# Conv phase: the LayerNorm mean's channel sum moves from per-chunk TensorE matmuls to accumulating DMAs on the gpsimd queue

A Trainium2 kernel in raw Bass, reviewed for correctness before it was run.

## The reference

~~~python
import math
import jax
import jax.numpy as jnp
from jax import lax
import numpy as np
D_MODEL = 1024
BATCH = 1
SEQ = 1024
DEPTH = 1
DEC_BATCH = 8
DEC_SEQ = 8
PAST_LEN = 1024
PAGE_SIZE = 128
N_HEADS = 16
HEAD_DIM = 64
N_KV_HEADS = 4
GQA_GROUP = N_HEADS // N_KV_HEADS
WINDOW = 128
ATTN_BLOCK = WINDOW
Q_DIM = N_HEADS * HEAD_DIM
KV_DIM = N_KV_HEADS * HEAD_DIM
N_BUCKETS = 32
MAX_EXACT = N_BUCKETS // 2
MAX_DISTANCE = 128
D_CONV = D_MODEL
CONV_WIDTH = 31
N_GROUPS = 4
EXPERTS_PER_GROUP = 8
N_EXPERTS = N_GROUPS * EXPERTS_PER_GROUP
TOP_K = 2
D_EXPERT = 256
MOE_BLOCK = 128
EPS = 1e-6
IN_DIM = 2 * D_CONV + Q_DIM + 2 * KV_DIM + 2 * D_MODEL
SPLITS = [D_CONV, 2 * D_CONV, 2 * D_CONV + Q_DIM, 2 * D_CONV + Q_DIM + KV_DIM,
          2 * D_CONV + Q_DIM + 2 * KV_DIM, 2 * D_CONV + Q_DIM + 2 * KV_DIM + D_MODEL]
kernel_name = "hybrid_conformer_swa_hmoe_step"
def rmsnorm(x, g):
    xf = x.astype(jnp.float32)
    y = xf * lax.rsqrt(jnp.mean(xf * xf, axis=-1, keepdims=True) + EPS)
    return (y * g.astype(jnp.float32)).astype(x.dtype)
def layernorm(x, g, b):
    xf = x.astype(jnp.float32)
    xc = xf - jnp.mean(xf, axis=-1, keepdims=True)
    var = jnp.mean(xc * xc, axis=-1, keepdims=True)
    y = xc * lax.rsqrt(var + EPS) * g.astype(jnp.float32) + b.astype(jnp.float32)
    return y.astype(x.dtype)
def t5_bucket(dist):
    n = jnp.maximum(dist, 0)
    nf = jnp.maximum(n, 1).astype(jnp.float32)
    large = MAX_EXACT + (jnp.log(nf / MAX_EXACT) / math.log(MAX_DISTANCE / MAX_EXACT)
                         * (N_BUCKETS - MAX_EXACT)).astype(jnp.int32)
    return jnp.where(n < MAX_EXACT, n, jnp.minimum(large, N_BUCKETS - 1))
def project(xn, w_in, q_norm_g, k_norm_g):
    lead = xn.shape[:-1]
    h = xn @ w_in
    a, b, q, k, v, ga, gb = jnp.split(h, SPLITS, axis=-1)
    glu = a * jax.nn.sigmoid(b)
    q = rmsnorm(q.reshape(lead + (N_KV_HEADS, GQA_GROUP, HEAD_DIM)), q_norm_g)
    k = rmsnorm(k.reshape(lead + (N_KV_HEADS, HEAD_DIM)), k_norm_g)
    v = v.reshape(lead + (N_KV_HEADS, HEAD_DIM))
    return glu, q, k, v, ga, gb
def conv_branch(glu_hist, w_dw, b_dw, conv_ln_g, conv_ln_b, w_conv_out, b_conv_out):
    y = lax.conv_general_dilated(glu_hist, w_dw[:, None, :], window_strides=(1,), padding='VALID',
                                 dimension_numbers=('NWC', 'WIO', 'NWC'),
                                 feature_group_count=D_CONV) + b_dw
    y = jax.nn.silu(layernorm(y, conv_ln_g, conv_ln_b))
    return y @ w_conv_out + b_conv_out
def window_attention(q, k, v, q_pos, k_pos, rel_bias, attn_sinks):
    s = jnp.einsum('...qkgd,...skd->...qskg', q, k).astype(jnp.float32) * (HEAD_DIM ** -0.5)
    dist = q_pos[..., :, None] - k_pos[..., None, :]
    valid = (dist >= 0) & (dist < WINDOW) & (k_pos[..., None, :] >= 0)
    bias = rel_bias.reshape(N_BUCKETS, N_KV_HEADS, GQA_GROUP)[t5_bucket(dist)].astype(jnp.float32)
    s = jnp.where(valid[..., None, None], s + bias, -jnp.inf)
    sink = jnp.broadcast_to(attn_sinks.reshape(N_KV_HEADS, GQA_GROUP).astype(jnp.float32),
                            s.shape[:-3] + (1,) + s.shape[-2:])
    p = jax.nn.softmax(jnp.concatenate([s, sink], axis=-3), axis=-3)[..., :-1, :, :]
    return jnp.einsum('...qskg,...skd->...qkgd', p.astype(v.dtype), v)
def hier_moe(xn, w_grp, b_grp, w_router, b_router, w_gate, w_up, w_down):
    t = xn.shape[0]
    g_logits = (xn @ w_grp).astype(jnp.float32) + b_grp.astype(jnp.float32)
    grp = jnp.argmax(g_logits, axis=-1)
    p_grp = jnp.take_along_axis(jax.nn.softmax(g_logits, axis=-1), grp[:, None], axis=-1)
    e_logits = ((xn @ w_router).astype(jnp.float32) + b_router.astype(jnp.float32)).reshape(
        t, N_GROUPS, EXPERTS_PER_GROUP)
    e_logits = jnp.take_along_axis(e_logits, grp[:, None, None], axis=1)[:, 0]
    top_p, top_i = lax.top_k(jax.nn.softmax(e_logits, axis=-1), TOP_K)
    weights = p_grp * top_p / jnp.sum(top_p, axis=-1, keepdims=True)
    eid = grp[:, None].astype(jnp.int32) * EXPERTS_PER_GROUP + top_i.astype(jnp.int32)
    n_pairs = t * TOP_K
    e_flat = eid.reshape(n_pairs)
    order = jnp.argsort(e_flat).astype(jnp.int32)
    e_sorted = e_flat[order]
    counts = jnp.bincount(e_flat, length=N_EXPERTS).astype(jnp.int32)
    starts = jnp.cumsum(counts) - counts
    pcounts = (counts + MOE_BLOCK - 1) // MOE_BLOCK * MOE_BLOCK
    pends = jnp.cumsum(pcounts)
    pstarts = pends - pcounts
    dest = pstarts[e_sorted] + jnp.arange(n_pairs, dtype=jnp.int32) - starts[e_sorted]
    n_blocks = -(-(n_pairs + N_EXPERTS * (MOE_BLOCK - 1)) // MOE_BLOCK)
    rows = n_blocks * MOE_BLOCK
    tok_buf = jnp.zeros((rows,), jnp.int32).at[dest].set(order // TOP_K)
    w_buf = jnp.zeros((rows,), jnp.float32).at[dest].set(weights.reshape(n_pairs)[order])
    blk_start = jnp.arange(n_blocks, dtype=jnp.int32) * MOE_BLOCK
    blk_expert = jnp.minimum(jnp.sum(blk_start[:, None] >= pends[None, :], axis=1), N_EXPERTS - 1)
    xb = xn[tok_buf].reshape(n_blocks, MOE_BLOCK, D_MODEL)
    def expert_block(args):
        xblk, e = args
        hid = jax.nn.silu(xblk @ w_gate[e]) * (xblk @ w_up[e])
        return hid @ w_down[e]
    yb = lax.map(expert_block, (xb, blk_expert)).reshape(rows, D_MODEL)
    return jnp.zeros_like(xn).at[tok_buf].add(yb * w_buf[:, None].astype(yb.dtype))
def finish_layer(x, conv_out, attn_o, ga, gb, w_attn_out, w_out, norm_ffn_g,
                 w_grp, b_grp, w_router, b_router, w_gate, w_up, w_down):
    bsz, t = x.shape[0], x.shape[1]
    attn_out = attn_o.reshape(bsz, t, Q_DIM) @ w_attn_out
    merged = jax.nn.sigmoid(ga) * conv_out + jax.nn.sigmoid(gb) * attn_out
    h = x + merged @ w_out
    hn = rmsnorm(h, norm_ffn_g).reshape(bsz * t, D_MODEL)
    return h + hier_moe(hn, w_grp, b_grp, w_router, b_router, w_gate, w_up, w_down).reshape(bsz, t, D_MODEL)
def setup_inputs(seed: int = 0) -> dict:
    key = jax.random.key(seed)
    ks = jax.random.split(key, 28)
    def nrm(k, shape, scale):
        return jax.random.normal(k, shape, jnp.float32) * scale
    return {
        "x_prompt": nrm(ks[0], (BATCH, SEQ, D_MODEL), 1.0),
        "x_sample": nrm(ks[1], (DEC_BATCH, DEC_SEQ, D_MODEL), 1.0),
        "state_conv": nrm(ks[2], (DEC_BATCH, CONV_WIDTH - 1, D_CONV), 0.5),
        "cache_k": nrm(ks[3], (DEC_BATCH, WINDOW, N_KV_HEADS, HEAD_DIM), 1.0),
        "cache_v": nrm(ks[4], (DEC_BATCH, WINDOW, N_KV_HEADS, HEAD_DIM), 1.0),
        "norm_attn_g": 1.0 + nrm(ks[5], (D_MODEL,), 0.05),
        "w_in": nrm(ks[6], (D_MODEL, IN_DIM), D_MODEL ** -0.5),
        "q_norm_g": 1.0 + nrm(ks[7], (HEAD_DIM,), 0.05),
        "k_norm_g": 1.0 + nrm(ks[8], (HEAD_DIM,), 0.05),
        "rel_bias": nrm(ks[9], (N_BUCKETS, N_HEADS), 0.5),
        "attn_sinks": nrm(ks[10], (N_HEADS,), 0.5),
        "w_dw": nrm(ks[11], (CONV_WIDTH, D_CONV), CONV_WIDTH ** -0.5),
        "b_dw": nrm(ks[12], (D_CONV,), 0.02),
        "conv_ln_g": 1.0 + nrm(ks[13], (D_CONV,), 0.05),
        "conv_ln_b": nrm(ks[14], (D_CONV,), 0.02),
        "w_conv_out": nrm(ks[15], (D_CONV, D_MODEL), D_CONV ** -0.5),
        "b_conv_out": nrm(ks[16], (D_MODEL,), 0.02),
        "w_attn_out": nrm(ks[17], (Q_DIM, D_MODEL), Q_DIM ** -0.5),
        "w_out": nrm(ks[18], (D_MODEL, D_MODEL), D_MODEL ** -0.5),
        "norm_ffn_g": 1.0 + nrm(ks[19], (D_MODEL,), 0.05),
        "w_grp": nrm(ks[20], (D_MODEL, N_GROUPS), D_MODEL ** -0.5),
        "b_grp": nrm(ks[21], (N_GROUPS,), 0.01),
        "w_router": nrm(ks[22], (D_MODEL, N_EXPERTS), D_MODEL ** -0.5),
        "b_router": nrm(ks[23], (N_EXPERTS,), 0.01),
        "w_gate": nrm(ks[24], (N_EXPERTS, D_MODEL, D_EXPERT), D_MODEL ** -0.5),
        "w_up": nrm(ks[25], (N_EXPERTS, D_MODEL, D_EXPERT), D_MODEL ** -0.5),
        "w_down": nrm(ks[26], (N_EXPERTS, D_EXPERT, D_MODEL), D_EXPERT ** -0.5),
    }
def reference(x_prompt, x_sample, state_conv, cache_k, cache_v, norm_attn_g, w_in, q_norm_g, k_norm_g,
              rel_bias, attn_sinks, w_dw, b_dw, conv_ln_g, conv_ln_b, w_conv_out, b_conv_out,
              w_attn_out, w_out, norm_ffn_g, w_grp, b_grp, w_router, b_router, w_gate, w_up, w_down):
    y_prompt = x_prompt
    y_sample = x_sample
    for _layer in range(DEPTH):
        bsz, t = y_prompt.shape[0], y_prompt.shape[1]
        xn = rmsnorm(y_prompt, norm_attn_g)
        glu, q, k, v, ga, gb = project(xn, w_in, q_norm_g, k_norm_g)
        glu_hist = jnp.concatenate([jnp.zeros((bsz, CONV_WIDTH - 1, D_CONV), glu.dtype), glu], axis=1)
        conv_out = conv_branch(glu_hist, w_dw, b_dw, conv_ln_g, conv_ln_b, w_conv_out, b_conv_out)
        nblk = t // ATTN_BLOCK
        qb = q.reshape(bsz, nblk, ATTN_BLOCK, N_KV_HEADS, GQA_GROUP, HEAD_DIM)
        kb = k.reshape(bsz, nblk, ATTN_BLOCK, N_KV_HEADS, HEAD_DIM)
        vb = v.reshape(bsz, nblk, ATTN_BLOCK, N_KV_HEADS, HEAD_DIM)
        k_band = jnp.concatenate([jnp.concatenate([jnp.zeros_like(kb[:, :1]), kb[:, :-1]], axis=1), kb], axis=2)
        v_band = jnp.concatenate([jnp.concatenate([jnp.zeros_like(vb[:, :1]), vb[:, :-1]], axis=1), vb], axis=2)
        q_pos = jnp.arange(t, dtype=jnp.int32).reshape(nblk, ATTN_BLOCK)
        k_pos = jnp.concatenate([q_pos - ATTN_BLOCK, q_pos], axis=-1)
        o = window_attention(qb, k_band, v_band, q_pos, k_pos, rel_bias, attn_sinks)
        o = o.reshape(bsz, t, N_KV_HEADS, GQA_GROUP, HEAD_DIM)
        y_prompt = finish_layer(y_prompt, conv_out, o, ga, gb, w_attn_out, w_out, norm_ffn_g,
                                w_grp, b_grp, w_router, b_router, w_gate, w_up, w_down)
        state_conv_prompt = glu_hist[:, -(CONV_WIDTH - 1):]
        cache_k_prompt = k[:, -WINDOW:]
        cache_v_prompt = v[:, -WINDOW:]
        xn = rmsnorm(y_sample, norm_attn_g)
        glu, q, k, v, ga, gb = project(xn, w_in, q_norm_g, k_norm_g)
        glu_hist = jnp.concatenate([state_conv.astype(glu.dtype), glu], axis=1)
        conv_out = conv_branch(glu_hist, w_dw, b_dw, conv_ln_g, conv_ln_b, w_conv_out, b_conv_out)
        k_all = jnp.concatenate([cache_k.astype(k.dtype), k], axis=1)
        v_all = jnp.concatenate([cache_v.astype(v.dtype), v], axis=1)
        q_pos = PAST_LEN + jnp.arange(y_sample.shape[1], dtype=jnp.int32)
        k_pos = jnp.concatenate([PAST_LEN - WINDOW + jnp.arange(WINDOW, dtype=jnp.int32), q_pos])
        o = window_attention(q, k_all, v_all, q_pos, k_pos, rel_bias, attn_sinks)
        y_sample = finish_layer(y_sample, conv_out, o, ga, gb, w_attn_out, w_out, norm_ffn_g,
                                w_grp, b_grp, w_router, b_router, w_gate, w_up, w_down)
        state_conv_sample = glu_hist[:, -(CONV_WIDTH - 1):]
        cache_k_sample = k_all[:, -WINDOW:]
        cache_v_sample = v_all[:, -WINDOW:]
    return (y_prompt, y_sample, state_conv_prompt, cache_k_prompt, cache_v_prompt,
            state_conv_sample, cache_k_sample, cache_v_sample)
_drawn_inputs = setup_inputs
def setup_inputs(seed=0):
    import zlib
    import numpy as np
    out = dict(_drawn_inputs(seed))
    spreads = {}
    factors = {'q_norm_g': 2.931,
     'attn_sinks': 7.774,
     'conv_ln_b': 3.376,
     'b_grp': 23.667,
     'b_router': 2.704}
    for name, (base, spread) in spreads.items():
        noise = np.random.default_rng([zlib.crc32(name.encode()), seed]).standard_normal(out[name].shape)
        drawn = base * np.exp(spread * noise) if base else spread * noise
        out[name] = jnp.asarray(drawn.astype(out[name].dtype))
    for name, factor in factors.items():
        out[name] = (out[name] * factor).astype(out[name].dtype)
    return out
~~~

## The kernel before

This version passed the check below.

Parts that the change does not touch are left out, as marked.

~~~python
from contextlib import ExitStack
import numpy as np
import concourse.bass as bass
from concourse import mybir
F32 = mybir.dt.float32
F16 = mybir.dt.float16
I32 = mybir.dt.int32
U32 = mybir.dt.uint32
ALU = mybir.AluOpType
ACT = mybir.ActivationFunctionType
AX = mybir.AxisListType
ds = bass.ds
P = 128
D = 1024
KC = D // P
SEQ = 1024
NSEQ, DSEQ = 8, 8
T = SEQ + NSEQ * DSEQ
NT = SEQ // P
TT = NT + 1
TP = TT * P
THIRD = 364
TM = 3 * THIRD
TS = NSEQ * DSEQ
HS = TS // 2
SU = 8
HD, NH, NKV = 64, 16, 4
GQ = NH // NKV
KVW = NKV * HD
QKVW = D + 2 * KVW
WIN = 128
SW = WIN + HS
NB = 32
RW = 383
COPIES = 32
TAPS = 31
HIST = TAPS - 1
SLEN = HIST + DSEQ
GLU_W = HIST + SEQ + NSEQ * SLEN
COL_A, COL_B, COL_Q, COL_GA, COL_GB = 0, D, 2 * D, 2 * D + QKVW, 3 * D + QKVW
IN_DIM = 4 * D + QKVW
NG, EPG = 4, 8
NE = NG * EPG
DE = 256
BLK = 128
NOV = 16
NBLK = NE + 2 * NOV
NCOL = (T + BLK - 1) // BLK * NE + 1
RP = 8 + NE
EPS = 1e-6
NEG = -1.0e30
S_X, S_W, S_H = 64.0, 128.0, 32.0
UNSCALE = 1.0 / (S_X * S_W)
# ... lines 54 to 63 left out
def attention_phase(nc, sem, g, A):
    with ExitStack() as c:
        def sb(name, shape, dt):
            return c.enter_context(nc.sbuf_tensor(name, shape, dt))
        def ps(name, shape, dt):
            return c.enter_context(nc.psum_tensor(name, shape, dt))
# ... lines 70 to 201 left out
        def _(pool):
# ... lines 203 to 230 left out
            for b4 in range(4):
                for r in range(GQ):
# ... lines 233 to 237 left out
                    pool.dma_start(g.s_nsink[row:row + DSEQ, :],
                                   bass.AP(tensor=A["attn_sinks"].tensor, offset=r,
                                           ap=[[0, DSEQ], [GQ, NKV]]),
                                   allow_slow_non_contiguous=True).then_inc(ssnk_ld, 16)
            with pool.Fori(2, TT) as t:
                root(t)
# ... lines 244 to 246 left out
        def _(act):
            def x_squares(t):
                act.wait_ge(x_ld[t % 4], 16 * (t // 4 + 1))
                if t:
                    act.wait_ge(sum_done, t)
                act.activation(junk, x_in[:, t % 4], ACT.Square, accum_out=x_ss[:, t:t + 1]).then_inc(sum_done, 1)
            def w_cut(k):
                act.wait_ge(w_ld[k % 4], 16 * (k // 4 + 1))
# ... lines 255 to 325 left out
            def turned_p(t, grp, first):
# ... lines 327 to 330 left out
                act.activation(pT_h[:, grp % 2, 0:n], psT[:, 0:n], ACT.Copy, scale=S_X).then_inc(T_high, 1)
            def tile(t, first=False, last=False):
                lo = P if first else 0
                split_qkv(t)
# ... lines 335 to 357 left out
        def _(dve):
# ... lines 359 to 362 left out
            def x_scale(t):
                dve.wait_ge(sum_done, t + 1)
                dve.tensor_scalar(x_ms[:, t:t + 1], x_ss[:, t:t + 1], 1.0 / D, EPS, ALU.mult, ALU.add).then_inc(mean_done, 1)
                dve.wait_ge(rstd_done, t + 1)
# ... lines 367 to 514 left out
        def _(pe):
            pe.wait_ge(cst_ld, 16)
            pe.wait_ge(msk_ld, 16)
            pe.wait_ge(gq_ld, 16)
            pe.matmul(psP[0:NH, 0:RW], rel[:], bucket[:], start=True, stop=True).then_inc(dist_mm, 1)
            def x_turn(t):
                pe.wait_ge(xg_done, t + 1)
# ... lines 522 to 589 left out
            def values(t, grp, first):
# ... lines 591 to 601 left out
                last.then_inc(o_done, 1)
            def tile(t, first=False, last=False):
                turn_qk(t)
                if not last:
# ... lines 606 to 661 left out
def conv_phase(nc, sem, g, A):
    with ExitStack() as c:
        def sb(name, shape, dt):
            return c.enter_context(nc.sbuf_tensor(name, shape, dt))
        W32 = 3
        NP = 5 * KC + 2
# ... lines 668 to 684 left out
        psb = c.enter_context(nc.psum_tensor("c_psb", [P, 3, 512], F32))
        psa = c.enter_context(nc.psum_tensor("c_psa", [P, 3, 512], F32))
        psm = c.enter_context(nc.psum_tensor("c_psm", [P, 2, 512], F32))
        room = g.caT[:].rearrange("p a k n -> p (a k n)")
        room32 = room.bitcast(F32)
        used = [0]
        def take(n):
            used[0] += n
            return room[:, used[0] - n:used[0]]
        def take32(n):
            used[0] += 2 * n
            return room32[:, used[0] // 2 - n:used[0] // 2]
        s_kT_h, s_kT_l = (take(2 * NSEQ * WIN).rearrange("p (m w) -> p m w", w=WIN) for _ in range(2))
        s_v_h, s_v_l = (take(NSEQ * KVW).rearrange("p (b n) -> p b n", b=NSEQ) for _ in range(2))
        s_p = take32(SU * SW).rearrange("p (u n) -> p u n", u=SU)
        s_pT_h, s_pT_l = (take(SU * P).rearrange("p (u n) -> p u n", u=SU) for _ in range(2))
        s_pn_h, s_pn_l = (take(SU * P)[0:HS].rearrange("p (u n) -> p u n", u=SU) for _ in range(2))
        s_on = room32[:, used[0] // 2:used[0] // 2 + SU * HD].rearrange("p (u d) -> p u d", u=SU)
        s_qT_h, s_qT_l = (take(8 * TS).rearrange("p (b m) -> p b m", b=NSEQ) for _ in range(2))
        s_kn_h, s_kn_l = (take(2 * TS).rearrange("p (l n) -> p l n", l=2) for _ in range(2))
        s_vn_h, s_vn_l = (take(2 * KVW)[0:HS].rearrange("p (h n) -> p h n", h=2) for _ in range(2))
        s_st = take32(8 * SU).rearrange("p (a u) -> p a u", a=8)
        ps_q = psm[0:HD].rearrange("p a (b m) -> p a b m", b=NSEQ)
        ps_k = psa[0:HD, 0, 0:NKV * TS].rearrange("p (a l n) -> p a l n", a=2, l=2)
        ps_s = psm[:, :, 0:2 * SW].rearrange("p a (h n) -> p a h n", h=2)
        ps_t = psm[:].rearrange("p a (u n) -> p a u n", u=4)
        ps_n = psm[0:HS].rearrange("p a (u n) -> p a u n", u=4)
        ps_o = psm[:, 0].rearrange("p (u d) -> p u d", u=SU)
        ps_oT = psm[0:HD].rearrange("d a (r n) -> d a r n", r=GQ)
        y_odd = room32[:, 0:SEQ]
        prods = room32[:, SEQ:SEQ + TAPS * TS].rearrange("p (n j) -> p n j", j=TAPS)
        s_q_mm, s_k_mm, s_q_high, s_kn_high, s_kT_high, s_v_high, s_vn_high = (sem("s_" + n) for n in (
            "q_mm", "k_mm", "q_high", "kn_high", "kT_high", "v_high", "vn_high"))
# ... lines 718 to 724 left out
        def sample_oT(buf, r):
            rows = slice((r % 2) * HD, (r % 2 + 1) * HD)
            return buf[rows, :, SEQ:SEQ + TS].rearrange("d (a g e) n -> d a g e n", a=2, e=2)[:, :, :, r // 2]
        def sample_oT_ps(r):
            return ps_oT[:, :, r].rearrange("d a (g n) -> d a g n", g=2)
        w_ld, w_high, w_low = sem("c_w_ld"), sem("c_w_high"), sem("c_w_low")
        taps_ld, vec_ld, hist_ld, hist_st, setup = (
            sem("c_taps"), sem("c_vec"), sem("c_hist"), sem("c_hist_st"), sem("c_setup"))
        hist_ps = sem("c_hist_ps")
        b_mm, a_mm, ga_mm, ex_mm = sem("c_b"), sem("c_a"), sem("c_ga"), sem("c_ex")
        th_done, a_out, glu_done, glu_free = sem("c_th"), sem("c_aout"), sem("c_glu"), sem("c_glu_free")
        tap_done = sem("c_tap")
        ga_out, ga_st, gb_out, v_out, v_st = (
            sem("c_ga_out"), sem("c_ga_st"), sem("c_gb_out"), sem("c_v_out"), sem("c_v_st"))
        mean_mm, cent, sqd, var_mm, v_done, sq_root, r_done = (
            sem("c_mean"), sem("c_cent"), sem("c_sqd"), sem("c_var"), sem("c_var_out"), sem("c_root"), sem("c_r"))
        z_done, zt, zi, u_done, hi_done, lo_done = (
            sem("c_z"), sem("c_zt"), sem("c_zi"), sem("c_u"), sem("c_hi"), sem("c_lo"))
        block = c.enter_context(nc.Block())
        o32 = rstd[:, 0:D]
        gates = region[:, 0:4 * TM].rearrange("p (a i n) -> p a i n", a=2, i=2)
        m_bias = sb("m_bias", [P, KC], F32)
        m_conv = g.f_new[:, 0:2 * THIRD].rearrange("p (a n) -> p a n", a=2)
        m_u = gate[:, 2 * THIRD:3 * THIRD]
        m_sum = gate[:, 0:2 * THIRD].rearrange("p (a n) -> p a n", a=2)
        m_banks = (psm[:, 0, 0:THIRD], psm[:, 1, 0:THIRD], psb[:, 0, 0:THIRD], psb[:, 1, 0:THIRD])
        m_g_ld, m_g_used, m_b_ld = (sem("m_g_ld0"), sem("m_g_ld1")), sem("m_g_used"), sem("m_b_ld")
        m_o_ld, m_o_high, m_o_low = sem("m_o_ld"), sem("m_o_high"), sem("m_o_low")
        m_mm, m_out, m_u_done, m_done, m_hi, m_lo = (
            sem("m_mm"), sem("m_out"), sem("m_u"), sem("m_m"), sem("m_hi"), sem("m_lo"))
        NTAP = TAPS
        even_done, odd_done, prod_done, taps_go = sem("c_even"), sem("c_odd"), sem("c_prod"), sem("c_taps_go")
        def slot(buf, n):
            if isinstance(n, int):
                return buf[:, n % 2]
            return buf[:, ds(n % 2, 1)].rearrange("p a n -> p (a n)")
        def slot32(n):
            if isinstance(n, int):
                return w32[:, n % W32]
            return w32[:, ds(n % W32, 1)].rearrange("p a n -> p (a n)")
        def thirds(buf):
            return buf.rearrange("p (s n) -> p s n", s=3)
        def row(buf, k):
            if isinstance(k, int):
                return buf[:, k, :]
            return buf[:, ds(k, 1), :].rearrange("p a n -> p (a n)")
        @block.sync
        def _(sp):
            sp.dma_start(taps[:], A["tapsT"]).then_inc(taps_ld, 16)
            sp.dma_start(vecs[:], A["conv_vecs"]).then_inc(vec_ld, 16)
            sp.dma_start(A["ck_sample"][:, WIN - DSEQ:WIN, :], g.k_s[0:TS, :]).then_inc(s_knew_st, 16)
            sp.dma_start(A["cv_sample"][:, WIN - DSEQ:WIN, :], g.v_s[0:TS, :]).then_inc(s_vnew_st, 16)
            sp.sem_inc(w_ld, 16 * W32)
            with sp.Fori(W32, NP) as n:
                sp.wait_ge(w_ld, 16 * n)
                sp.wait_ge(w_low, n)
                sp.dma_start(slot32(n), A["w_feat"][ds(n, 1)].rearrange("a p n -> (a p) n")).then_inc(w_ld, 16)
            sp.dma_start(m_bias[:], A["b_conv_outT"]).then_inc(m_b_ld, 16)
            for j in range(KC):
                n = NP + j
                if n < 6 * KC:
                    sp.wait_ge(w_ld, 16 * n)
                    sp.wait_ge(w_low, n)
                    sp.dma_start(slot32(n), A["w_feat"][n]).then_inc(w_ld, 16)
                if j:
                    sp.wait_ge(m_o_low, j)
                else:
                    sp.wait_ge(z_done, KC)
                sp.dma_start(o32, A["w_out"][j * P:(j + 1) * P, :]).then_inc(m_o_ld, 16)
        @block.gpsimd
        def _(pool):
            pool.wait_ge(setup, 1)
            with pool.Fori(0, KC) as k:
                pool.wait_ge(hist_ld, 16 * k)
                pool.wait_ge(glu_free, k + 1)
                pool.wait_ge(hist_st, 16 * k)
                pool.wait_ge(hist_ps, 16 * k)
                pool.dma_start(glu[:, ds(k % 2, 1), HIST + SEQ:].rearrange("p a (b n) -> p (a b) n", b=NSEQ)[:, :, 0:HIST],
                               A["stateT"][ds(k * P, P)]).then_inc(hist_ld, 16)
                pool.wait_ge(glu_done, 2 * k + 2)
                pool.dma_start(A["sc_prompt"][ds(k * P, P), :],
                               glu[:, ds(k % 2, 1), SEQ:SEQ + HIST].rearrange("p a n -> p (a n)")).then_inc(hist_ps, 16)
                pool.dma_start(A["sc_sample"][ds(k * P, P)],
                               glu[:, ds(k % 2, 1), HIST + SEQ:].rearrange("p a (b n) -> p (a b) n", b=NSEQ)
                               [:, :, DSEQ:]).then_inc(hist_st, 16)
            pool.wait_ge(hist_st, 16 * KC)
            pool.wait_ge(hist_ps, 16 * KC)
            pool.wait_ge(s_knew_st, 16)
            pool.wait_ge(s_vnew_st, 16)
            by_chunk = A["gates"].rearrange("(i j) p n -> j p i n", i=2)
            pool.wait_ge(ga_st, 16 * KC)
            pool.wait_ge(u_done, KC)
            for j in range(KC):
                pool.wait_ge(v_st, 16 * (j + 1))
                if j > 1:
                    pool.wait_ge(m_g_used, j - 1)
                pool.dma_start(gates[:, j % 2], by_chunk[j]).then_inc(m_g_ld[j % 2], 16)
        @block.scalar
        def _(act):
            def cut(n, pos):
                act.wait_ge(w_ld, 16 * n + 16)
                act.activation(w_h[:, pos], slot32(n).rearrange("p (k m) -> p k m", k=KC), ACT.Copy,
                               scale=S_W).then_inc(w_high, 1)
            def glu_b(k):
                act.wait_ge(b_mm, k + 1)
                act.wait_ge(glu_done, 2 * k)
                act.activation(thirds(th), psb[:, :, 0:THIRD], ACT.Tanh, scale=0.5 * UNSCALE).then_inc(th_done, 1)
            def glu_a(k):
                act.wait_ge(a_mm, k + 1)
                act.activation(thirds(a_s), psa[:, :, 0:THIRD], ACT.Copy, scale=0.5 * UNSCALE).then_inc(a_out, 1)
            def first_taps(k, p):
                act.wait_ge(glu_done, 2 * k + 1)
                act.wait_ge(even_done, k)
                act.sem_inc(taps_go, 1)
                act.activation(row(y, k)[:, 0:SEQ], glu[:, p, 0:SEQ], ACT.Identity,
                               scale=taps[:, ds(k, 1), 0:1].rearrange("p a b -> p (a b)"),
                               bias=vecs[:, 0, ds(k, 1)]).then_inc(even_done, 1)
                act.wait_ge(tap_done, NTAP * k)
                act.sem_inc(taps_go, 1)
                act.activation(y_odd, glu[:, p, 1:1 + SEQ], ACT.Copy,
                               scale=taps[:, ds(k, 1), 1:2].rearrange("p a b -> p (a b)")).then_inc(odd_done, 1)
            def sample_taps(k, p):
                act.wait_ge(glu_done, 2 * k + 2)
                act.sem_inc(taps_go, 1)
                seqs = glu[:, p, HIST + SEQ:].rearrange("p (b n) -> p b n", b=NSEQ)
                for j in range(TAPS):
                    out = prods[:, :, j].rearrange("p (b i) -> p b i", b=NSEQ)
                    tap = taps[:, ds(k, 1), j:j + 1].rearrange("p a b -> p (a b)")
                    if j == 0:
# ... lines 854 to 857 left out
            def gate_a_leaves(k):
                act.wait_ge(ga_mm, k + 1)
                act.wait_ge(ga_st, 16 * k)
                act.activation(thirds(gate[:]), psb[:, :, 0:THIRD], ACT.Tanh, scale=0.5 * UNSCALE).then_inc(ga_out, 1)
                act.wait_ge(ga_out, k + 1)
                act.dma_start(A["gates"][ds(k, 1)].rearrange("a p n -> (a p) n"), gate[:]).then_inc(ga_st, 16)
# ... lines 864 to 898 left out
            def sample_out():
                act.wait_ge(s_oT_mm, 1)
                for r in range(GQ):
                    act.activation(sample_oT(g.oT_h, r), sample_oT_ps(r), ACT.Copy, scale=S_X).then_inc(s_oT_high, 1)
            def chunk(u, p, first=False):
                k = 2 * u + p
                glu_b(k)
# ... lines 906 to 946 left out
            cut(38, 2)
            act.wait_ge(hist_st, 16 * KC)
            act.wait_ge(hist_ps, 16 * KC)
            act.wait_ge(v_done, 1)
            act.activation(rstd, var, ACT.Sqrt).then_inc(sq_root, 1)
# ... lines 952 to 959 left out
            def swish_high(k):
                act.wait_ge(u_done, k + 1)
                act.activation(row(g.caT_h, k), row(y, k), ACT.Copy, scale=0.5 * S_X).then_inc(hi_done, 1)
            swish(0)
            swish(1)
# ... lines 965 to 1007 left out
        def _(dve):
            dve.memset(glu[:, :, 0:HIST], 0.0).then_inc(setup, 1)
            dve.memset(ones[:], 1.0 / D).then_inc(setup, 1)
            dve.sem_inc(w_low, W32 - 1)
            dve.sem_inc(glu_free, 2)
# ... lines 1013 to 1022 left out
            def chunk(k, p):
                dve.wait_ge(th_done, k + 1)
                dve.wait_ge(a_out, k + 1)
                dve.wait_ge(hist_ld, 16 * k + 16)
                dve.scalar_tensor_tensor(glu[:, p, HIST:HIST + SEQ], th[:, 0:SEQ], 1.0, a_s[:, 0:SEQ],
                                         op0=ALU.add, op1=ALU.mult).then_inc(glu_done, 1)
# ... lines 1029 to 1052 left out
            def sample_softmax():
# ... lines 1054 to 1067 left out
                dve.tensor_tensor(s_st[:, 2].rearrange("p (g h) -> p g h", h=2),
                                  s_st[:, 1].rearrange("p (g h) -> p g h", h=2), sink_b, ALU.subtract).then_inc(s_stat, 1)
                dve.memset(y[:, :, T:TM], 0.0).then_inc(setup, 1)
                dve.wait_ge(vec_ld, 16)
                dve.tensor_scalar(halves[:], vecs[:, 1:3], 0.5, None, ALU.mult).then_inc(setup, 1)
# ... lines 1073 to 1094 left out
            def sample_out():
                dve.wait_ge(s_oT_high, GQ)
                for r in range(GQ):
                    dve.scalar_tensor_tensor(sample_oT(g.oT_l, r), sample_oT_ps(r), S_X, sample_oT(g.oT_h, r),
                                             op0=ALU.mult, op1=ALU.subtract).then_inc(s_oT_low, 1)
            def conv(k, p, u, first=False):
                seqs = glu[:, p, HIST + SEQ:].rearrange("p (b n) -> p b n", b=NSEQ)
                y_p = row(y, k)[:, 0:SEQ]
# ... lines 1103 to 1106 left out
                for j in range(2, TAPS):
                    tap = taps[:, ds(k, 1), j:j + 1].rearrange("p a b -> p (a b)")
                    y_j = y_odd if j % 2 else y_p
                    if j > 3:
                        dve.wait_ge(tap_done, NTAP * k + j - 3)
                    dve.scalar_tensor_tensor(y_j, glu[:, p, j:j + SEQ], tap, y_j, op0=ALU.mult,
                                             op1=ALU.add).then_inc(tap_done, 1)
                    if first and j == 13:
                        sample_norm()
# ... lines 1116 to 1121 left out
                    if j == (27 if first else 22):
                        low(4 * k + 7, 3)
                dve.wait_ge(prod_done, TAPS * k + TAPS)
                dve.tensor_reduce(y_s, prods, AX.X, ALU.add).then_inc(tap_done, 1)
                dve.wait_ge(tap_done, NTAP * k + TAPS - 2)
                dve.tensor_tensor(y_p, y_p, y_odd, ALU.add).then_inc(tap_done, 1)
                dve.wait_ge(tap_done, NTAP * k + NTAP)
                dve.sem_inc(glu_free, 1)
            low(0, 0)
# ... lines 1131 to 1155 left out
            low(37, 1)
            dve.wait_ge(mean_mm, 1)
            for k in range(KC):
                prompt = y[:, k, 0:SEQ].rearrange("p (s n) -> p s n", s=2)
                dve.tensor_tensor(prompt, prompt, psm[:], ALU.subtract).then_inc(cent, 1)
                dve.tensor_tensor(y[:, k, SEQ:TM], y[:, k, SEQ:TM], psb[:, 0, 0:TM - SEQ], ALU.subtract).then_inc(cent, 1)
            low(38, 2)
            dve.wait_ge(var_mm, 1)
            dve.wait_ge(ga_st, 16 * KC)
            dve.tensor_scalar(thirds(var), psb[:, :, 0:THIRD], EPS, None, ALU.add).then_inc(v_done, 1)
            dve.wait_ge(sq_root, 1)
            dve.reciprocal(rstd, rstd).then_inc(r_done, 1)
# ... lines 1168 to 1185 left out
            def scale(k):
                dve.tensor_tensor(row(y, k), row(y, k), rstd, ALU.mult).then_inc(z_done, 1)
            dve.wait_ge(sqd, KC)
            scale(0)
# ... lines 1190 to 1205 left out
            dve.wait_ge(lo_done, KC)
            dve.memset(g.mT_h[:, :, TM:TP], 0.0).then_inc(m_lo, 1)
            dve.memset(g.mT_l[:, :, TM:TP], 0.0).then_inc(m_lo, 1)
            def low_out(j):
                dve.wait_ge(m_o_high, j + 1)
# ... lines 1211 to 1222 left out
            def merged_low(j, s):
                n = 3 * j + s
                dve.wait_ge(m_hi, n + 1)
                dve.scalar_tensor_tensor(g.mT_l[:, j, s * THIRD:(s + 1) * THIRD], m_sum[:, n % 2], 0.5 * S_X,
                                         g.mT_h[:, j, s * THIRD:(s + 1) * THIRD], op0=ALU.mult,
                                         op1=ALU.subtract).then_inc(m_lo, 1)
            for j in range(KC):
                merged_sum(j, 0)
                if j < KC - 2:
                    low(42 + j, (42 + j) % 4)
                merged_low(j, 0)
                merged_sum(j, 1)
                low_out(j)
                merged_low(j, 1)
                merged_sum(j, 2)
                dve.wait_ge(m_done, 3 * j + 3)
                dve.sem_inc(m_g_used, 1)
                merged_low(j, 2)
        @block.tensor
        def _(pe):
            def product(n, pos, out, done, by_col, some=(0, 1, 2)):
                pe.wait_ge(w_low, n + W32)
                for s in some:
                    cols = slice(s * THIRD, (s + 1) * THIRD)
                    for k in range(KC):
                        last = mm3(pe, out[:, s, 0:THIRD], (w_h[:, pos, k], w_l[:, pos, k]),
                                   (by_col[0][:, k, cols], by_col[1][:, k, cols]), k == 0, k == KC - 1)
                if 2 in some:
                    last.then_inc(done, 1)
            xn, o = (g.xnT_h, g.xnT_l), (g.oT_h, g.oT_l)
            def mean(k, first=False, last=False):
                pe.wait_ge(tap_done, NTAP * k + NTAP)
                for n in range(2):
                    done = pe.matmul(psm[:, n], ones[:], row(y, k)[:, n * 512:(n + 1) * 512], start=first, stop=last)
                return done
            def half(j):
                return slice(HD * (j // 2), HD * (j // 2) + HD)
            def sample_turn():
                for h in range(NH):
                    out = ps_q[:, h // 8].rearrange("d b (h i) -> d b h i", h=8)[:, :, h % 8]
                    last = pe.transpose(out, g.q_s[0:TS, h * HD:(h + 1) * HD], g.ident[0:TS, 0:TS])
                last.then_inc(s_q_mm, 1)
                for grp in range(NKV):
                    last = pe.transpose(ps_k[:, grp // 2, grp % 2], g.k_s[0:TS, grp * HD:(grp + 1) * HD], g.ident[0:TS, 0:TS])
                last.then_inc(s_k_mm, 1)
            def sample_scores():
                pe.wait_ge(s_q_low, 2)
                pe.wait_ge(s_kn_low, 2)
                pe.wait_ge(s_kT_low, 1)
                for grp in range(NKV):
                    r, heads = half(grp), slice(32 * (grp % 2), 32 * (grp % 2) + 32)
                    if grp > 1:
                        pe.wait_ge(s_logit, grp - 1)
                    for h in range(2):
                        out = ps_s[:, grp % 2, h]
                        for b4 in range(4):
                            b = 4 * h + b4
                            stat = tuple(q[r, b, heads] for q in (s_qT_h, s_qT_l))
                            mm3(pe, out[32 * b4:32 * b4 + 32, 0:WIN], stat,
                                (s_kT_h[r, (grp % 2) * NSEQ + b, :], s_kT_l[r, (grp % 2) * NSEQ + b, :]), True, True)
                            last = mm3(pe, out[32 * b4:32 * b4 + 32, WIN:SW], stat,
                                       (s_kn_h[r, grp % 2, HS * h:HS * h + HS], s_kn_l[r, grp % 2, HS * h:HS * h + HS]),
                                       True, True)
                    last.then_inc(s_mm, 1)
            def sample_turn_probs():
# ... lines 1288 to 1298 left out
            def sample_values():
# ... lines 1300 to 1302 left out
                for u in range(SU):
                    grp, h = u // 2, u % 2
                    cols = slice(grp * HD, (grp + 1) * HD)
                    for b4 in range(4):
                        rows = slice(32 * b4, 32 * b4 + 32)
                        mm3(pe, ps_o[rows, u], (s_pT_h[:, u, rows], s_pT_l[:, u, rows]),
                            (s_v_h[:, 4 * h + b4, cols], s_v_l[:, 4 * h + b4, cols]), True, False)
                        last = mm3(pe, ps_o[rows, u], (s_pn_h[:, u, rows], s_pn_l[:, u, rows]),
                                   (s_vn_h[:, h, cols], s_vn_l[:, h, cols]), False, True)
                last.then_inc(s_o_mm, 1)
            def sample_turn_out():
# ... lines 1314 to 1318 left out
            def first_chunk():
                sample_turn()
                product(0, 0, psb, b_mm, xn)
                sample_scores()
                product(1, 1, psa, a_mm, xn, (0, 1))
                sample_turn_probs()
                product(1, 1, psa, a_mm, xn, (2,))
                sample_turn_new()
                pe.wait_ge(th_done, 1)
                product(2, 2, psb, ga_mm, xn, (0,))
                sample_values()
                product(2, 2, psb, ga_mm, xn, (1,))
                sample_turn_out()
                product(2, 2, psb, ga_mm, xn, (2,))
                pe.wait_ge(a_out, 1)
                product(3, 3, psa, ex_mm, xn)
            def chunk(u, p, first=False):
                k = 2 * u + p
                if p or not first:
                    pe.wait_ge(ga_out, k)
                product(4 * k, 0, psb, b_mm, xn)
                if p:
                    pe.wait_ge(gb_out, u + 1)
                elif not first:
                    pe.wait_ge(v_out, u)
                product(4 * k + 1, 1, psa, a_mm, xn)
                pe.wait_ge(th_done, k + 1)
                product(4 * k + 2, 2, psb, ga_mm, xn)
                pe.wait_ge(a_out, k + 1)
                if first:
                    pe.wait_ge(s_oT_low, GQ)
                product(4 * k + 3, 3, psa, ex_mm, o if p else xn)
                if p or not first:
                    mean(k - 1, first)
            first_chunk()
            chunk(0, 1, True)
            with pe.Fori(1, KC // 2) as u:
                for p in range(2):
                    chunk(u, p)
            pe.wait_ge(ga_out, KC)
            product(32, 0, psb, ex_mm, xn)
            pe.wait_ge(v_out, 4)
            product(33, 1, psa, ex_mm, o)
            pe.wait_ge(gb_out, 5)
            mean(KC - 1, False, True)
            for k in range(KC):
                last = pe.matmul(psb[:, 0, 0:TM - SEQ], ones[:], y[:, k, SEQ:TM], start=k == 0, stop=k == KC - 1)
            last.then_inc(mean_mm, 1)
            pe.wait_ge(v_out, 5)
            product(34, 2, psa, ex_mm, xn)
            pe.wait_ge(cent, 2 * KC)
            for k in range(KC):
                pe.wait_ge(sqd, k + 1)
                for s in range(3):
                    last = pe.matmul(psb[:, s, 0:THIRD], ones[:], sq[:, k, s * THIRD:(s + 1) * THIRD],
                                     start=k == 0, stop=k == KC - 1)
            last.then_inc(var_mm, 1)
            pe.wait_ge(gb_out, 6)
            product(35, 3, psa, ex_mm, o)
            pe.wait_ge(v_done, 1)
            product(36, 0, psb, ex_mm, xn)
            pe.wait_ge(v_out, 6)
            product(37, 1, psa, ex_mm, o)
            pe.wait_ge(gb_out, 7)
            product(38, 2, psb, ex_mm, xn)
            pe.wait_ge(v_out, 7)
            product(39, 3, psa, ex_mm, o)
            def merged(j, s):
                n = 3 * j + s
                pos = (40 + j) % 4
                if s == 0:
                    pe.wait_ge(w_low, 40 + j + W32)
                if n in (2, 3):
                    pe.wait_ge(gb_out, 8)
                if n > 3:
                    pe.wait_ge(m_out, n - 3)
                cols = slice(s * THIRD, (s + 1) * THIRD)
                for k in range(KC):
                    if n == 0:
                        pe.wait_ge(lo_done, k + 1)
                    last = mm3(pe, m_banks[n % 4], (w_h[:, pos, k], w_l[:, pos, k]),
                               (g.caT_h[:, k, cols], g.caT_l[:, k, cols]), k == 0, k == KC - 1)
                last.then_inc(m_mm, 1)
            for j in range(KC):
                for s in range(3):
                    merged(j, s)
def ffn_phase(nc, sem, g, A):
    with ExitStack() as c:
        def sb(name, shape, dt):
            return c.enter_context(nc.sbuf_tensor(name, shape, dt))
        def ps(name, shape, dt):
            return c.enter_context(nc.psum_tensor(name, shape, dt))
        GU = 2 * DE
        HK = KC // 2
        W_GU, W_DN = KC * GU, 2 * D
# ... lines 1414 to 1521 left out
        BATCHES = ((0, 4), (4, 7), (7, TT))
        PICKS = (1, 2, 4)
        MARKS = (1, 3, 6)
# ... lines 1525 to 1604 left out
        def _(pool):
# ... lines 1606 to 1613 left out
            def scatter_pairs(n):
                pool.wait_ge(slots_done, n + 1)
                for t in range(*BATCHES[n]):
                    rows = P if t < NT else TS
                    for k in range(2):
                        pool.indirect_dma_start(out=A["pair_dram"],
                                                out_offset=bass.IndirectOffsetOnAxis(ap=dest[0:rows, k, t:t + 1], axis=0),
                                                in_=pair[0:rows, k, t, :], in_offset=None).then_inc(scat, 16)
            def gather(b, p, u, first=False):
                if not first:
                    pool.wait_ge(xg_ld[p], 16 * u)
# ... lines 1625 to 1629 left out
                pool.indirect_dma_start(out=xg[:, p], out_offset=None, in_=A["hn_dram"],
                                        in_offset=bass.IndirectOffsetOnAxis(ap=idx[:, p:p + 1], axis=0),
                                        bounds_check=T - 1, oob_is_err=False).then_inc(xg_ld[p], 16)
            def scatter(b, p, u, first=False):
                if not first:
                    pool.wait_ge(y_st[p], 16 * u)
# ... lines 1636 to 1639 left out
                pool.indirect_dma_start(out=A["y_all"],
                                        out_offset=bass.IndirectOffsetOnAxis(ap=idx_y[:, p:p + 1], axis=0),
                                        in_=y_o[:, p], in_offset=None, compute_op=ALU.add,
                                        bounds_check=T - 1, oob_is_err=False).then_inc(y_st[p], 16)
            pool.iota(pair[:].bitcast(U32)[:, :, :, 0], [[0, 2], [P, TT]], base=0, channel_multiplier=1).then_inc(toks, 1)
            pool.wait_ge(toks, 1)
# ... lines 1646 to 1681 left out
        def _(act):
# ... lines 1683 to 1686 left out
            def squares(t):
                act.wait_ge(h_done, t + 1)
                act.wait_ge(mean_done, t)
                if t > 1:
                    act.wait_ge(hn_st, 16 * (t - 1))
                act.activation(hn[:, t % 2], x_in[:, t % 3], ACT.Square, accum_out=ss[:]).then_inc(sum_done, 1)
            def exps(n):
                a, b = BATCHES[n]
# ... lines 1695 to 1714 left out
            def hidden(b):
                act.wait_ge(hT_done, b + 1)
                act.wait_ge(y_mm, b)
                act.activation(hT_h, psX, ACT.Copy, scale=0.5 * UNSCALE * UNSCALE * S_H).then_inc(hT_high, 1)
            def result(b, p, u, first=False):
                act.wait_ge(y_mm, b + 1)
                if not first:
                    act.wait_ge(y_st[p], 16 * u)
                act.activation(y_o[:, p], psY, ACT.Copy, scale=weight(b)).then_inc(y_out, 1)
            def body(b, i, v, u, first=False):
                p = i % 2
                gate(b, p)
# ... lines 1727 to 1773 left out
        def _(dve):
# ... lines 1775 to 1779 left out
            def residual(t):
                dve.wait_ge(mm, t + 1)
                dve.wait_ge(x_ld[t % 3], 16 * (t // 3 + 1))
                dve.scalar_tensor_tensor(x_in[:, t % 3], psH[:, t % 2], UNSCALE, x_in[:, t % 3], op0=ALU.mult,
                                         op1=ALU.add).then_inc(h_done, 1)
            def mean(t):
                dve.wait_ge(sum_done, t + 1)
                dve.tensor_scalar(ms[:], ss[:], 1.0 / D, EPS, ALU.mult, ALU.add).then_inc(mean_done, 1)
            def normed(t):
# ... lines 1789 to 1919 left out
            def hidden(b):
                dve.wait_ge(hT_high, b + 1)
                dve.scalar_tensor_tensor(hT_l, psX, 0.5 * UNSCALE * UNSCALE * S_H, hT_h, op0=ALU.mult,
                                         op1=ALU.subtract).then_inc(hT_low, 1)
            def body(b, i, first=False):
                p = i % 2
                gate(b, p)
# ... lines 1927 to 1997 left out
        def _(pe):
# ... lines 1999 to 2034 left out
            def turn(b, p, u):
# ... lines 2036 to 2039 left out
                last.then_inc(xT_done, 1)
            def gate_up(b, p, first=False):
                pe.wait_ge(gu_low[0], b + 1)
                pe.wait_ge(gu_low[1], b + 1)
# ... lines 2044 to 2113 left out
def program(nc, arrays, debug=None):
    A = dict(arrays)
    A["dist_dram"] = nc.dram_tensor("dist_dram", [COPIES * NH, RW], F32).ap()
    A["gates"] = nc.dram_tensor("gates", [2 * KC, P, TM], F32).ap()
    A["hn_dram"] = nc.dram_tensor("hn_dram", [TP, D], F32).ap()
    A["pair_dram"] = nc.dram_tensor("pair_dram", [P * NCOL, 2], F32).ap()
    g = OnChip()
    with ExitStack() as c:
        def sb(name, shape, dt, ctx=c):
            return ctx.enter_context(nc.sbuf_tensor(name, shape, dt))
        held = []
        def sem(name):
            held.append(nc.alloc_semaphore(name=name))
# ... lines 2127 to 2216 left out
OUTPUTS = {"y_all": (TP, D), "sc_prompt": (D, HIST), "ck_prompt": (WIN, KVW), "cv_prompt": (WIN, KVW),
           "sc_sample": (D, NSEQ, HIST), "ck_sample": (NSEQ, WIN, KVW), "cv_sample": (NSEQ, WIN, KVW)}
def kernel(**inputs):
# ... lines 2220 to 2223 left out
    aps = {n: nc.dram_tensor(n, a.shape, mybir.dt.from_np(a.dtype), kind="ExternalInput").ap()
           for n, a in arrays.items()}
    aps.update({n: nc.dram_tensor(n, s, F32, kind="ExternalOutput").ap() for n, s in OUTPUTS.items()})
# ... lines 2227 to 2235 left out
~~~

## The change

The LayerNorm mean over 1024 channels used to cost two fp32 matmuls per channel chunk inside the main conv loop, plus eight more for the sample columns at the end. The new code lets the gpsimd queue add finished chunks of `y` into an SBUF row buffer `y_sum` with accumulating DMAs, one chunk behind the convolution. TensorE then needs only two matmuls per output bank at the end: one on `y_sum` (chunks 0 to 6) and one on chunk 7. The buffer is placed in the part of `caT` that is free once sample attention has finished.

~~~diff
--- before.py
+++ after.py
@@ -751,8 +751,10 @@
         m_g_ld, m_g_used, m_b_ld = (sem("m_g_ld0"), sem("m_g_ld1")), sem("m_g_used"), sem("m_b_ld")
         m_o_ld, m_o_high, m_o_low = sem("m_o_ld"), sem("m_o_high"), sem("m_o_low")
         m_mm, m_out, m_u_done, m_done, m_hi, m_lo = (
             sem("m_mm"), sem("m_out"), sem("m_u"), sem("m_m"), sem("m_hi"), sem("m_lo"))
+        y_sum = room32[:, SEQ + TAPS * TS:SEQ + TAPS * TS + TM]
+        sum_done = sem("c_sum")
         NTAP = TAPS
         even_done, odd_done, prod_done, taps_go = sem("c_even"), sem("c_odd"), sem("c_prod"), sem("c_taps_go")
         def slot(buf, n):
             if isinstance(n, int):
@@ -793,21 +795,34 @@
                 sp.dma_start(o32, A["w_out"][j * P:(j + 1) * P, :]).then_inc(m_o_ld, 16)
         @block.gpsimd
         def _(pool):
             pool.wait_ge(setup, 1)
-            with pool.Fori(0, KC) as k:
-                pool.wait_ge(hist_ld, 16 * k)
+            def history(k):
+                p = ds(k % 2, 1)
+                if not isinstance(k, int) or k:
+                    pool.wait_ge(hist_ld, 16 * k)
+                    pool.wait_ge(hist_st, 16 * k)
+                    pool.wait_ge(hist_ps, 16 * k)
                 pool.wait_ge(glu_free, k + 1)
-                pool.wait_ge(hist_st, 16 * k)
-                pool.wait_ge(hist_ps, 16 * k)
-                pool.dma_start(glu[:, ds(k % 2, 1), HIST + SEQ:].rearrange("p a (b n) -> p (a b) n", b=NSEQ)[:, :, 0:HIST],
+                pool.dma_start(glu[:, p, HIST + SEQ:].rearrange("p a (b n) -> p (a b) n", b=NSEQ)[:, :, 0:HIST],
                                A["stateT"][ds(k * P, P)]).then_inc(hist_ld, 16)
                 pool.wait_ge(glu_done, 2 * k + 2)
                 pool.dma_start(A["sc_prompt"][ds(k * P, P), :],
-                               glu[:, ds(k % 2, 1), SEQ:SEQ + HIST].rearrange("p a n -> p (a n)")).then_inc(hist_ps, 16)
+                               glu[:, p, SEQ:SEQ + HIST].rearrange("p a n -> p (a n)")).then_inc(hist_ps, 16)
                 pool.dma_start(A["sc_sample"][ds(k * P, P)],
-                               glu[:, ds(k % 2, 1), HIST + SEQ:].rearrange("p a (b n) -> p (a b) n", b=NSEQ)
+                               glu[:, p, HIST + SEQ:].rearrange("p a (b n) -> p (a b) n", b=NSEQ)
                                [:, :, DSEQ:]).then_inc(hist_st, 16)
+            def add_up(k):
+                pool.wait_ge(tap_done, NTAP * k)
+                pool.wait_ge(sum_done, 16 * (k - 1))
+                pool.dma_start(y_sum, row(y, k - 1), accum_op=ALU.add).then_inc(sum_done, 16)
+            history(0)
+            history(1)
+            pool.wait_ge(tap_done, NTAP)
+            pool.dma_start(y_sum, row(y, 0)).then_inc(sum_done, 16)
+            with pool.Fori(2, KC) as k:
+                history(k)
+                add_up(k)
             pool.wait_ge(hist_st, 16 * KC)
             pool.wait_ge(hist_ps, 16 * KC)
             pool.wait_ge(s_knew_st, 16)
             pool.wait_ge(s_vnew_st, 16)
@@ -1249,13 +1264,17 @@
                                    (by_col[0][:, k, cols], by_col[1][:, k, cols]), k == 0, k == KC - 1)
                 if 2 in some:
                     last.then_inc(done, 1)
             xn, o = (g.xnT_h, g.xnT_l), (g.oT_h, g.oT_l)
-            def mean(k, first=False, last=False):
-                pe.wait_ge(tap_done, NTAP * k + NTAP)
+            def mean():
+                pe.wait_ge(sum_done, 16 * (KC - 1))
+                pe.wait_ge(tap_done, NTAP * KC)
                 for n in range(2):
-                    done = pe.matmul(psm[:, n], ones[:], row(y, k)[:, n * 512:(n + 1) * 512], start=first, stop=last)
-                return done
+                    cols = slice(n * 512, (n + 1) * 512)
+                    pe.matmul(psm[:, n], ones[:], y_sum[:, cols], start=True, stop=False)
+                    pe.matmul(psm[:, n], ones[:], y[:, KC - 1, cols], start=False, stop=True)
+                pe.matmul(psb[:, 0, 0:TM - SEQ], ones[:], y_sum[:, SEQ:TM], start=True, stop=False)
+                pe.matmul(psb[:, 0, 0:TM - SEQ], ones[:], y[:, KC - 1, SEQ:TM], start=False, stop=True).then_inc(mean_mm, 1)
             def half(j):
                 return slice(HD * (j // 2), HD * (j // 2) + HD)
             def sample_turn():
                 for h in range(NH):
@@ -1347,10 +1366,8 @@
                 pe.wait_ge(a_out, k + 1)
                 if first:
                     pe.wait_ge(s_oT_low, GQ)
                 product(4 * k + 3, 3, psa, ex_mm, o if p else xn)
-                if p or not first:
-                    mean(k - 1, first)
             first_chunk()
             chunk(0, 1, True)
             with pe.Fori(1, KC // 2) as u:
                 for p in range(2):
@@ -1359,12 +1376,9 @@
             product(32, 0, psb, ex_mm, xn)
             pe.wait_ge(v_out, 4)
             product(33, 1, psa, ex_mm, o)
             pe.wait_ge(gb_out, 5)
-            mean(KC - 1, False, True)
-            for k in range(KC):
-                last = pe.matmul(psb[:, 0, 0:TM - SEQ], ones[:], y[:, k, SEQ:TM], start=k == 0, stop=k == KC - 1)
-            last.then_inc(mean_mm, 1)
+            mean()
             pe.wait_ge(v_out, 5)
             product(34, 2, psa, ex_mm, xn)
             pe.wait_ge(cent, 2 * KC)
             for k in range(KC):
~~~

## The check

The check is the build for the chip, then a run in the instruction-level simulator with its race detector on. The run must end, and the outputs must be finite and agree with the reference within bounds. The ways it can end:

A. it passes
B. a data race: two accesses to the same memory (SBUF, PSUM or DRAM) that nothing orders, a PSUM bank conflict among them
C. a semaphore race: a wait that different increments can meet, or an increment or clear that is not ordered with a wait and can change what the wait sees
D. deadlock or hang: instructions wait on each other for ever, whether the build finds the cycle, the simulator stops, or the run times out
E. NaN or inf turns up in an output or on the way
F. wrong values: finite, but they differ from the reference by more than the check allows
G. a read of memory that was never written or still holds another tile's data, or an access out of bounds
H. the build refuses the kernel: no space, an operand or instruction that the hardware rules do not allow, or a check of the builder such as low-precision accumulation
I. the chip stops the program with an error

## The review, before the run

**Placement of `y_sum`.** In fp32 words of `room32`, `y_odd` is 0..1024 and `prods` is 1024..3008 (1024 + 31·64). `y_sum` is 3008..4100, so it touches neither. It does overlap sample-attention storage: the end of `s_v_h` (2048..3072), all of `s_v_l` (3072..4096) and the first four words of `s_p` (4096..5376). Those are last read by TensorE in `sample_turn_probs` and `sample_values`, and the latter ends with `last.then_inc(s_o_mm, 1)`.

The first write to `y_sum` follows `pool.wait_ge(tap_done, NTAP)`. That count needs all of `conv(0)`, which runs `sample_norm()` at j == 13. `sample_norm` normalises `ps_o` and so must wait for the values; its body is not shown. A second path gives the same order. `prods` already overlaps `s_v_h`, so ScalarE may write it only after the values, and VectorE waits for `prod_done` before the 30th increment. This overlap deserves the least trust, and both paths close it.

**End of life of `y_sum`.** `caT_h` is rewritten only in `swish_high`, after `u_done`, which lies behind `mean_mm`. If `sq` shares this room, its writes come after `cent`, also behind `mean_mm`.

**Counts on `tap_done`.** Each chunk gives 29 taps, one reduce and one add, so 31 = `NTAP`. `add_up(k)` waits for 31·k, so chunk k−1 is complete, sample columns included. The padding columns T:TM were zeroed in `sample_softmax`, earlier in VectorE order. The copy of row 0 therefore initialises all 1092 columns.

**Counts on `sum_done`.** The copy gives 16. The loop runs k = 2..7, waits for 16·(k−1) = 16..96, and ends at 112 = `16 * (KC - 1)`, the value TensorE waits for. Each DMA waits for the one before it, so two accumulates never overlap and no wait can be met by a mixture. The Trainium skill's "DMA: Bandwidth & Descriptors" asks for exactly this wait between accumulates on the same bytes, and permits accumulation on the gpsimd queue.

**Rows summed.** Row 0 is copied, rows 1..6 are added, and row 7 enters through its own matmul. Nothing is missed or counted twice.

**Overwriting `y`.** VectorE subtracts the mean in place only after `mean_mm`. TensorE raises it after `sum_done` reaches 112, so every DMA read of `y` has finished.

**Deadlock.** `history(k+1)` needs `glu_free >= k + 2`, which means `conv(k-1)` is done. That is the same event `add_up(k)` waits for, so the new wait holds back no history load that could have gone earlier. The early `pool.wait_ge(tap_done, NTAP)` likewise matches the `glu_free >= 3` of `history(2)`. The chain through `sum_done` depends only on DMAs already issued.

**Waits taken from TensorE.** The old `mean(k - 1)` held TensorE on `tap_done` in every chunk after the first. `psb` and `psa` are still guarded by `ga_out`, `th_done`, `a_out`, `gb_out` and `v_out`, and weights by `w_low`. On ScalarE, `th`, `a_s`, `prods` and `y_odd` are guarded by `glu_done` and `tap_done` directly. Nothing visible leaned on the removed wait.

**PSUM.** The last earlier use of `psm` is the sample output, and `pe.wait_ge(s_oT_low, GQ)` remains in `chunk(0, 1, True)`. `psb` bank 0 is drained under `gb_out >= 5`. The three groups sit in three separate banks, each with its own start and stop, which satisfies the zero-region rule in the skill's "PSUM — Partial Sum Buffer".

**Shapes and build.** `row(y, k - 1)` is [128, 1092], because `scale(k)` pairs it with `rstd`, and it matches `y_sum`. `ds` with plain integers is already used in `first_taps(0, 0)`. One more semaphore is taken. The `accum_op` keyword on `dma_start` has no other use in the visible code, a small build risk.

**Numerics.** An fp32 sum of eight terms is at least as good as before.

Chances: A 86, B 5, C 1, D 2, E 1, F 2, G 1, H 2, I 0.

Forecast: A

## The result

The version passed the check. It also gave the right result on a Trainium2 chip.

## Which parts matter

Each of these was run through the same check:

- the change without its part at lines 806 to 810 (from `glu[:, ds(k % 2, 1), SEQ:SEQ + HIST].rearrange("p a n -> p (a n)")).th`) of the kernel before: deadlocked ("DeadlockException: Deadlock detected! / simulate(): machine quiescent with 11 timeline(s) still parked — deadlock: /   core 0 I-11169: parked on SemWait { wait: SyncWait { sync_type: semaphore, id: 132, ant_name: Some("c_w_low"), wait_mode: sem_ge_reg, wait_value: None, wait_reg: Some("SP_SP___fori_2466_i_snap_2469") }, receive_overhead_ns: 0 }")

## Why

**Result.** The version passed the check, race detector included, and gave the right result on a Trainium2 chip. One run with a part left out is shown. It settles less than it first seems to, as explained at the end.

**Memory under `y_sum`.** In fp32 words of `room32`, `prods` ends at 1024 + 31·64 = 3008. `y_sum` starts there and ends at 4100. It shares no word with `y_odd` or `prods`, but covers the end of `s_v_h`, all of `s_v_l` and four words of `s_p`.

The first write follows `pool.wait_ge(tap_done, NTAP)`. That count is reached only when all 31 increments of `conv(0)` are in. `sample_norm()` is called within that `conv`, at `j == 13`. So the first copy neither reads an unfinished row nor lands on sample values still in use.

**Initial contents.** The first DMA is a plain copy, `pool.dma_start(y_sum, row(y, 0))`. It fills all 1092 columns. Accumulating from the first row instead would have added to old sample-attention bytes (not run).

**One accumulate at a time.** `add_up(k)` waits for `sum_done` at 16·(k−1) before it issues the next DMA. The copy gives 16, and the six trips k = 2..7 bring the total to 112, which is `16 * (KC - 1)`. Each accumulate therefore starts after the previous one has fully landed. Were two read-modify-writes of the same bytes to overlap, additions could be lost (not run).

**Row and count match.** `pool.wait_ge(tap_done, NTAP * k)` says that chunks 0 to k−1 are complete, and the DMA reads `row(y, k - 1)`. Reading `row(y, k)` behind the same wait could have met VectorE and ScalarE still writing that row (not run).

**The last chunk.** Chunk 7 is not in `y_sum`; TensorE adds it from `y[:, KC - 1, cols]`. `sum_done` at 112 promises only chunks 0 to 6, so `pe.wait_ge(tap_done, NTAP * KC)` is needed as well. VectorE subtracts the mean from `y` in place only after `mean_mm`, hence after every DMA read of `y`.

**Progress of the gpsimd queue.** `glu_free` starts at 2 and gains one per `conv`. `history(k+1)` waits for `glu_free` at k+2, which means `conv(k-1)` is done. The `tap_done` wait in `add_up(k)`, placed just before it in the queue, asks for that same `conv`. The queue is therefore not made to wait for a later chunk than before. Whether a count one chunk larger would deadlock cannot be settled, because the lines that order VectorE's `chunk` and `conv` calls are left out.

**PSUM.** The three outputs are `psm[:, 0]`, `psm[:, 1]` and bank 0 of `psb`. Each has one `start=True` matmul followed directly by one `stop=True` matmul. `pe.wait_ge(gb_out, 5)` still precedes the write to `psb`.

**What the partial run shows.** The part left out replaces lines 806 to 810. It holds `add_up`, the calls `history(0)` and `history(1)`, the first copy and the new loop. Without it `history` is defined but never called.

In code order, VectorE's `chunk` waits at `dve.wait_ge(hist_ld, 16 * k + 16)` before its first write to `glu`, and in the printed code only the DMA inside `history` increments `hist_ld`. VectorE therefore stops there. SP's weight loop waits at `sp.wait_ge(w_low, n)` for increments that VectorE's later `low` calls would give. The message names SP's wait on `c_w_low`; reading the code places the root at the missing history loads.

So that run shows that the calls are needed. It does not test the `sum_done` chain, the placement of `y_sum`, or either wait in `mean()` separately.

## On a chip

The Trainium skill's "DMA: Bandwidth & Descriptors" reports that on trn2 another DMA's write to the same bytes is lost when it lands between an accumulate's read and its write, so the order between accumulates matters on silicon. The version gave the right result on a Trainium2 chip. Nothing shown says how often it was run there.

## The review in hindsight

The forecast was right. The step that decided it was the overlap arithmetic for `y_sum` (words 3008 to 4100) joined to `pool.wait_ge(tap_done, NTAP)`, together with the count of `sum_done` up to 112. The review also said openly that the body of `sample_norm` is not shown, and gave a second path through `prods`.

One sentence covers only part of the new waiting: "the new wait holds back no history load that could have gone earlier". It compares only the `tap_done` wait with `glu_free`. `add_up` also waits on `sum_done` for the previous accumulate. That wait can close no cycle either: the awaited DMA has already been issued, as the review says in the same paragraph.

The small build risk given to `accum_op` did not materialise.

## What to carry to other kernels

When a sum moves from PSUM accumulation to accumulating DMAs, check at least four things: the first transfer is a plain copy (or the buffer is zeroed first), each accumulate waits for the full completion of the transfer or zeroing before it, the count waited on covers the very row being read, and the final reader also waits for any term that bypasses the buffer. When new waits join a queue that also issues loads, compare each with the waits already there, since the run with the history calls left out shows that missing loads stop the whole program. A deadlock message may name an engine far from the cause, so follow each waiter back to the instruction that should have incremented its semaphore.
